# A change to a kernel

A Trainium2 kernel in Tile. Each change is traced through the code before it is run; then its result is given, and at the end why.

## The inputs

From the reference program:

~~~python
D_MODEL = 2048
BATCH = 1
SEQ = 1024
DEPTH = 1
F32 = jnp.float32
HEAD_DIM = 64
GROUP_WIDTH = D_MODEL // 4
D_MIX = 4 * GROUP_WIDTH
CONV_WIDTH = 3
RWKV_HEADS = GROUP_WIDTH // HEAD_DIM
RWKV_DECAY_RANK = 96
RWKV_A_RANK = 96
RWKV_GATE_RANK = 128
RWKV_GN_EPS = 64e-5
ATT_HEADS = GROUP_WIDTH // HEAD_DIM
ATT_KV_HEADS = max(1, ATT_HEADS // 4)
WINDOW = 128
ATT_BLOCK = 128
N_BUCKETS = 32
NEG_INF = -1e30
S5_CH = 16
S5_GROUPS = GROUP_WIDTH // S5_CH
S5_STATE = 64
N_EXPERT_GROUPS = 4
EXPERTS_PER_GROUP = 8
N_EXPERTS = N_EXPERT_GROUPS * EXPERTS_PER_GROUP
TOP_K = 2
D_EXPERT = D_MODEL // 4
MOE_BLOCK = 128
ALPHA = (2 * DEPTH) ** 0.25
BETA = (8 * DEPTH) ** -0.25
LN_EPS = 1e-5
RW_OFF = 3 * GROUP_WIDTH
RW_COLS = 3 * GROUP_WIDTH + RWKV_DECAY_RANK + RWKV_A_RANK + RWKV_GATE_RANK
ATT_OFF = RW_OFF + RW_COLS
ATT_Q = ATT_HEADS * HEAD_DIM
ATT_KV = ATT_KV_HEADS * HEAD_DIM
S5_OFF = ATT_OFF + ATT_Q + 2 * ATT_KV
N_IN = S5_OFF + GROUP_WIDTH
~~~

The reference program's inputs, by name, type and shape:

~~~text
x: float32 [1, 1024, 2048]
c: float32 [1, 2048]
w_ada: float32 [1, 2048, 12288]
b_ada: float32 [1, 12288]
ln_g: float32 [1, 2, 2048]
ln_b: float32 [1, 2, 2048]
w_in: float32 [1, 2048, 4672]
w_out: float32 [1, 2048, 2048]
conv_w: float32 [1, 3, 512]
rwkv_mu: float32 [1, 1856]
rwkv_w0: float32 [1, 512]
rwkv_w2: float32 [1, 96, 512]
rwkv_a0: float32 [1, 512]
rwkv_a2: float32 [1, 96, 512]
rwkv_g2: float32 [1, 128, 512]
rwkv_kk: float32 [1, 512]
rwkv_ka: float32 [1, 512]
rwkv_rk: float32 [1, 8, 64]
rwkv_gn_g: float32 [1, 512]
rwkv_gn_b: float32 [1, 512]
attn_sinks: float32 [1, 8]
rel_bias: float32 [32, 8]
s5_lambda_re: float32 [1, 32, 64]
s5_lambda_im: float32 [1, 32, 64]
s5_log_dt: float32 [1, 32]
s5_b_re: float32 [1, 32, 64, 16]
s5_b_im: float32 [1, 32, 64, 16]
s5_c_re: float32 [1, 32, 16, 64]
s5_c_im: float32 [1, 32, 16, 64]
s5_d: float32 [1, 32, 16]
s5_glu_w: float32 [1, 512, 512]
s5_glu_b: float32 [1, 512]
router_group_w: float32 [1, 2048, 4]
router_group_b: float32 [1, 4]
router_expert_w: float32 [1, 2048, 32]
router_expert_b: float32 [1, 32]
moe_w1: float32 [1, 32, 2048, 512]
moe_w3: float32 [1, 32, 2048, 512]
moe_w2: float32 [1, 32, 512, 2048]
~~~

## The kernel

This version passes the check below. Parts that the changes do not touch are left out, as marked.

~~~python
import math
from contextlib import ExitStack
import numpy as np
import concourse.bass as bass
import concourse.tile as tile
from concourse import mybir
from concourse.bass import ds
F32 = mybir.dt.float32
F32R = mybir.dt.float32r
I32 = mybir.dt.int32
AF = mybir.ActivationFunctionType
ALU = mybir.AluOpType
# ... lines 13 to 15 left out
D = 2048
S = 1024
HT = 512
# ... lines 19 to 22 left out
NCH = HT // 64
NEG = -1e30
NE, ND = 32, 15
NS = 3
# ... lines 27 to 40 left out
def _units():
    rkv = lambda j, i: ("rkv"[j] + str(i), RW + 512 * j + 128 * i, 128)
# ... lines 43 to 49 left out
UNITS = _units()
PT = {}
for _u in UNITS[:-1]:
    for _t in _u:
        PT[_t[0]] = len(PT)
def _perm():
    idx = []
    for u in UNITS:
        for _, c0, w in u:
# ... lines 59 to 61 left out
VEC = {}
# ... lines 63 to 65 left out
        VEC[name] = len(rows)
# ... lines 67 to 77 left out
NV = len(VROWS)
# ... lines 79 to 114 left out
    at, cols, n = {}, [], 0
    for k, v in d.items():
        v = np.asarray(v, np.float32).reshape(128, -1)
        at[k] = (n, v.shape[1])
# ... lines 119 to 124 left out
class K:
    def __init__(s, tc, io):
        s.tc, s.nc, s.io = tc, tc.nc, io
# ... lines 128 to 130 left out
        s.fill, s.debt, s.done = None, 0.0, set()
    def ps(s, tag, shape=(128, 512)):
        return s.psum.tile(list(shape), F32, name=tag, tag=tag, bufs=s.psb[tag])
    def mm(s, *a, **k):
        return s.pinned(s.nc.tensor.matmul(*a, **k))
    def tr(s, *a, **k):
        return s.pinned(s.nc.tensor.transpose(*a, **k))
# ... lines 138 to 141 left out
    def hop(s, us):
        s.debt += us
        while s.fill and s.debt > 0 and s.pump():
            pass
    def pump(s):
        c = next(s.fill, 0)
# ... lines 148 to 152 left out
                s.fill = None
        return c
    def need(s, *keys):
        for k in keys:
            while k not in s.done:
# ... lines 158 to 165 stand in the diff
        return s.M.tile([128, n], F32, name="t4", tag="t4", bufs=s.n4)
    def t8(s, n=2048):
        return s.M.tile([128, n], F32, name="t8", tag="t8", bufs=s.n8)
    def ev(s):
        return s.EV.tile([128, 512], F32, name="ev", tag="ev", bufs=s.nev)
    def vc(s, name, i=0):
        j = VEC[name] + i
        return s.vecs[:, j:j + 1]
# ... lines 174 to 187 left out
    def run(s, out):
        tc, nc, io = s.tc, s.nc, s.io
        dr = s.dram = s.pool("dram", space=DRAM)
        s.hB_d = dr.tile([KT, 128, HT], F32, name="hB_d")
        s.pT_d = dr.tile([len(PT), 128, 2 + S], F32, name="pT_d")
        s.yT_d = dr.tile([KT, 128, S], F32, name="yT_d")
        s.ys_d = dr.tile([4, 128, S], F32, name="ys_d")
# ... lines 195 to 197 left out
        s.F2_d = dr.tile([128, 8, 384], F32, name="F2_d")
        s.s5_tab = dr.tile([8, 128, 7, 512], F32, name="s5_tab")
# ... lines 200 to 207 left out
        s.vecs = cp.tile([128, NV], F32, name="vecs")
# ... lines 209 to 212 left out
        wp = s.W = tc.tile_pool(name="W", bufs=1)
        s.W = wp.__enter__()
        s.startup_and_mix()
        with tc.tile_pool(name="RT", bufs=1, side=s.R) as s.RT, tc.tile_pool(name="ps2", bufs=1, space=PSUM) as s.psum:
# ... lines 217 to 222 left out
            with tc.tile_pool(name="RT2", bufs=1, side=s.R) as P:
# ... lines 224 to 228 left out
    def wraw(s, src, i, kn):
        width = src.shape[1]
        raw = s.W.tile([128, 512], F32, name="wraw", tag="wraw", bufs=s.nwr)
# ... lines 232 to 234 left out
    def wsplit(s, raw, v):
        hi = s.W.tile([128, 512], F32R, name="whi", tag="whi", bufs=s.nws)
        lo = s.W.tile([128, 512], F32R, name="wlo", tag="wlo", bufs=s.nws)
# ... lines 238 to 262 left out
    def mm3(s, out, a, b, start, stop):
        mm = s.mm
        mm(out, a[0], b[0], start=start, stop=False)
        mm(out, a[0], b[1], start=False, stop=False)
        mm(out, a[1], b[0], start=False, stop=stop)
# ... lines 268 to 273 left out
    def unit(s, ws, ui, half):
        u = UNITS[ui]
        s5 = u[0][0] == "s5"
# ... lines 277 to 279 left out
        while k < KT:
            hi, lo = next(ws)
# ... lines 282 to 306 left out
    def load_k(s, src, col0, k):
        raw = s.W.tile([128, 512], F32, name="wraw", tag="wraw", bufs=s.nwr)
# ... lines 309 to 314 left out
        for half, ui in jobs:
# ... lines 316 to 328 left out
    def pl(s, name, half, n=128):
        t = s.tp()
        s.nc.sync.dma_start(t[:n, 62:576], s.pT_d[PT[name], :n, HT * half:HT * half + HT + 2])
        return t
# ... lines 333 to 338 left out
    def startup(s, P):
        nc, io, c = s.nc, s.io, s.c
# ... lines 341 to 349 left out
                pt = s.ps("tp")
# ... lines 351 to 354 left out
        first = UNITS[0] + UNITS[1] + UNITS[2]
# ... lines 356 to 359 left out
        for k2 in range(KT // 2):
            accm = []
            for j in range(2):
                a, ap = [P.tile([128, 256], F32, name="acm", tag="acm", bufs=4) for _ in range(2)]
                for q in range(2):
# ... lines 365 to 371 left out
                    E = nc.gpsimd
# ... lines 373 to 379 left out
            pm = s.ps("tp")
# ... lines 381 to 389 left out
            for kk in range(2):
# ... lines 391 to 394 left out
                for j, (a, wj) in enumerate(cols):
                    hi, lo = ws[a >= 448]
# ... lines 397 to 409 left out
                pt = s.ps("rwB")
# ... lines 411 to 422 left out
    def mod_part(s, ci):
        nc, io, E = s.nc, s.io, s.nc.gpsimd
        col = 2 * D + 512 * ci
        a = s.mt()
        for k in range(KT):
            w = s.mt()
            nc.sync.dma_start(w, io["w_ada"][128 * k:128 * k + 128, col:col + 512])
            E.tensor_tensor(w if k else a, w, s.cs[:, k:k + 1].to_broadcast([128, 512]), op=ALU.mult)
            if k:
                E.tensor_tensor(a, a, w, op=ALU.add)
        nc.sync.dma_start(s.ma_d[ci], a)
    def mod_row(s, out, ci, tmp, ps):
        nc = s.nc
        a, b = tmp
        nc.sync.dma_start(a, s.ma_d[ci])
        nc.sync.dma_start(b, s.io["b_ada"][0:1, 2 * D + 512 * ci:2 * D + 512 * ci + 512].to_broadcast([128, 512]))
        s.mm(ps, s.c["ones"], a, start=True, stop=True)
        nc.vector.scalar_tensor_tensor(out, ps, 0.0 if ci // 4 == 1 else 1.0, b, op0=ALU.add, op1=ALU.add)
    def emit(s, tile_, half, ap):
# ... lines 442 to 504 stand in the diff
        V.tensor_mul(BK[:, :, 0], v3(kk), v3(Di))
        V.tensor_scalar(a, a, -1.0, s.vc("ka", hp), op0=ALU.add, op1=ALU.mult)
# ... lines 507 to 513 stand in the diff
        G = s.t4().rearrange("p (q h t) -> p q h t", h=2, t=128)
        for g in range(NCH // 4):
            pms = [s.ps("rwB") for h in range(2)]
            for x in range(4):
                ch = 4 * g + 2 * (x % 2) + x // 2
                for h in range(2):
                    sl = slice(64 * h, 64 * h + 64)
                    s.mm(pms[h][:, x * 128:(x + 1) * 128], BK[sl, ch].rearrange("p a t -> p (a t)"),
                                     AR[sl, :, ch], start=True, stop=True)
            for h in range(2):
                pv = pms[h].rearrange("p (e x a t) -> p e x a t", e=2, x=2, a=2)
                hs = slice(4 * g + h, 4 * g + h + 3, 2)
# ... lines 526 to 531 stand in the diff
                              NA[32 * blk:32 * blk + 32].rearrange("p e x t -> p (e x) t")[:, :, 32 * blk:32 * blk + 32])
# ... lines 533 to 542 stand in the diff
            for x in range(4):
                s.tr(pt[:, x * 128:(x + 1) * 128], BK[:, 4 * g + 2 * (x % 2) + x // 2].rearrange("p a t -> p (a t)"), c["ident"])
            nc.scalar.copy(RB[:, :, 4 * g:4 * g + 4, 64:128], pt.rearrange("p (e x t) -> p e x t", e=2, t=64))
            pt = s.ps("rwB")
            for x in range(4):
                ch = 4 * g + 2 * (x % 2) + x // 2
                s.tr(pt[:, x * 128:(x + 1) * 128], vp[:, 64 * ch:64 * ch + 128], c["ident"])
            nc.scalar.copy(WV[64:128, :, 4 * g:4 * g + 4], pt[64:128].rearrange("p (e x t) -> p e x t", e=2, t=64))
            s.hop(0.6)
        pt = s.ps("rwB")
        for q in range(NCH // 2):
            s.tr(pt[:, q * 128:(q + 1) * 128], AR[:, 0, 2 * q:2 * q + 2].rearrange("p c t -> p (c t)"), c["ident"])
        nc.scalar.copy(G[:, :, :, 0:64], pt.rearrange("p (q h t) -> p q h t", h=2, t=64))
        s.hop(0.5)
        pk = s.ps("rwB")
        for ch in range(NCH):
            e = ch % 2
            for h in range(2):
# ... lines 561 to 566 stand in the diff
        tv = s.LO.tile([128, 8, 32], F32, name="tv", tag="tv", bufs=1)
        for t in range(1, 32):
# ... lines 569 to 574 stand in the diff
        nc.scalar.copy(XN, X.rearrange("p j t -> p t j"))
        xt_d = s.dram.tile([2 * NCH, 2, 4, 8, 32], F32, name="xt_d", tag="xt_d", bufs=2)
        xn_d = s.dram.tile([4, 2 * NCH, 2, 32, 8], F32, name="xn_d", tag="xn_d", bufs=2)
        for q in range(4):
            nc.sync.dma_start(xt_d[:, :, q].rearrange("x b j t -> (x b) (j t)"), X[32 * q:32 * q + 32].rearrange("p j t -> p (j t)"))
        nc.sync.dma_start(xn_d.rearrange("q x b t j -> (q x b) (t j)"), XN.rearrange("p t j -> p (t j)"))
        XT = s.t2().rearrange("p (x t) -> p x t", t=64)
        V.memset(XT, 0.0)
        xt = xt_d.rearrange("(e x) b q j t -> e b (q j) x t", e=2)
        for e in range(2):
            for b in range(2):
                nc.sync.dma_start(XT[64 * e + 32 * b:64 * e + 32 * b + 32, :, 32 * b:32 * b + 32], xt[e, b])
# ... lines 587 to 593 stand in the diff
            e = ch % 2
            for h in range(2):
                ix = (ch // 2) * 2 + h
                s.mm(pq[64 * e + 32:64 * e + 64, ix * 32:ix * 32 + 32], NA[0:32, e, ix, 32:64], X1[0:32, :, e * NCH + ix], start=True, stop=True)
        Q = s.t2(256).rearrange("p (x j) -> p x j", j=32)
        px = s.ps("rwB")
        for e in range(2):
            w = slice(64 * e + 32, 64 * e + 64)
            V.tensor_copy(Q[w], pq[w, 0:32 * NCH].rearrange("p (x j) -> p x j", j=32))
        s.hop(1)
        for e in range(2):
            w = slice(64 * e + 32, 64 * e + 64)
            for ix in range(NCH):
# ... lines 607 to 611 left out
        for g in range(NCH // 4):
            for e in range(2):
                pa = s.ps("rwB")
# ... lines 615 to 617 left out
                pv = pa[0:64].rearrange("p (x a t) -> p x a t", x=4, a=2)
                nc.scalar.copy(XA[0:64, e, 4 * g:4 * g + 4], pv[:, :, 0])
                V.tensor_copy(WV[0:64, e, 4 * g:4 * g + 4], pv[:, :, 1])
        PT = s.t2().rearrange("p (c t) -> p c t", t=64)
        R = AR[:, 1]
        for g in range(NCH // 4):
            pp = s.ps("rwB")
# ... lines 625 to 629 left out
            pv = pp.rearrange("p (x a t) -> p x a t", x=4, a=2)
            V.tensor_add(R[:, 4 * g:4 * g + 4], R[:, 4 * g:4 * g + 4], pv[:, :, 0])
            V.tensor_add(PT[:, 4 * g:4 * g + 4], pv[:, :, 1], c["eye2"][:, None, :].to_broadcast([128, 4, 64]))
        py = s.ps("rwA")
        St = s.St[hp]
        for ch in range(NCH):
            pS = s.ps("rwS", (128, 64))
            e = ch % 2
            for h in range(2):
                sl = slice(64 * h, 64 * h + 64)
                x = (ch // 2) * 2 + h
                s.mm(py[sl, ch * 64:ch * 64 + 64], WV[:, e, x], RB[:, e, x, 0:64], start=True, stop=False)
                s.mm(py[sl, ch * 64:ch * 64 + 64], St[sl], R[sl, ch], start=False, stop=True)
# ... lines 643 to 666 stand in the diff
        nc, V = s.nc, s.nc.vector
        nc.scalar.activation(r, x, AF.Ln)
        nc.scalar.activation(r, r, AF.Exp, scale=-0.5)
        V.tensor_mul(x, x, r)
        V.scalar_tensor_tensor(x, x, -0.5, r, op0=ALU.mult, op1=ALU.mult)
# ... lines 672 to 687 stand in the diff
        rb = s.ev()
        nc.sync.dma_start(rb[0:32, 0:8], s.io["rel_bias"])
        nc.gpsimd.memset(rb[32:33, 0:8], NEG)
        oh = s.ev()
        nc.sync.dma_start(oh[0:33, 0:384], s.io["oh"][0:33])
        pf = s.ps("rwA")
        s.mm(pf[0:8, 0:384], rb[0:33, 0:8], oh[0:33, 0:384], start=True, stop=True)
# ... lines 695 to 697 left out
        nc.sync.dma_start(s.F2_d, s.F_d[None].to_broadcast([128, 8, 384]))
    def at_kv(s, half):
        nc = s.nc
        kT, vt, av = s.t4(), s.t4()[:, 0:640].rearrange("p (b d) -> p b d", b=5), s.t4()
# ... lines 702 to 722 stand in the diff
            Sc = [s.t4().rearrange("p (h j) -> p h j", h=4) for _ in range(2)]
            for i in range(2):
                pss = [s.ps("rwB") for _ in range(2)]
                for y in range(2):
                    for kv in range(2):
                        sl = slice(64 * kv, 64 * kv + 64)
                        s.mm(pss[kv][:, y * nk:y * nk + nk], q[2 * i + y][sl, 64 + b * 128:64 + b * 128 + 128],
                                         kT[sl, b * 128 + k0:b * 128 + 256], start=True, stop=True)
                for kv in range(2):
                    V.scalar_tensor_tensor(Sc[kv][:, 2 * i:2 * i + 2, k0:], pss[kv][:, 0:2 * nk].rearrange("p (y j) -> p y j", y=2),
                                           0.125, bias[:, 4 * kv + 2 * i:4 * kv + 2 * i + 2, k0:], op0=ALU.mult, op1=ALU.add)
                s.hop(1.2)
            return k0, Sc
        def rest(b, k0, Sc):
            sm = s.LO.tile([128, 8, 5], F32, name="sm", tag="sm", bufs=2)
            mx, nm, es, rs, rc = [sm[:, :, i] for i in range(5)]
# ... lines 739 to 741 left out
            V.tensor_scalar(nm, mx, -1.0, None, op0=ALU.mult)
            V.tensor_sub(es, s.sinks, mx)
            nc.scalar.activation(es, es, AF.Exp)
            for h in range(8):
                o = Sc[h // 4][:, h % 4, k0:]
                nc.scalar.activation(o, o, AF.Exp, bias=sm[:, h, 1:2], accum_out=sm[:, h, 3:4])
            V.tensor_add(rc, rs, es)
            V.reciprocal(rc, rc)
            for h in range(8):
                o = Sc[h // 4][:, h % 4, k0:]
                V.tensor_scalar(o, o, sm[:, h, 4:5], None, op0=ALU.mult)
            s.hop(5)
# ... lines 754 to 759 stand in the diff
                    for h in range(4):
                        s.tr(pt[:, h * 128:h * 128 + 128], Sc[kv][:, h, kb * 128:kb * 128 + 128], c["ident"])
                    PT = s.t2()
                    if kb:
# ... lines 764 to 776 stand in the diff
    def s5_exp(s, x, n, P):
        V = s.nc.vector
        s.s5n += 1
        k, r, y = [P.tile([128, n], F32, name=f"e{s.s5n}_{i}") for i in range(3)]
# ... lines 781 to 790 left out
        V.tensor_scalar(y, y, 1.0, None, op0=ALU.add)
        V.tensor_scalar(ki, k, 127.0, 8388608.0, op0=ALU.add, op1=ALU.mult)
        V.tensor_mul(y, y, ki.bitcast(F32))
        return y
    def s5_params(s, P, keep):
        nc, c, io, V = s.nc, s.c, s.io, s.nc.vector
# ... lines 797 to 800 left out
        def kp(*sh):
# ... lines 802 to 813 left out
        s.rho = kp(32)
# ... lines 815 to 827 left out
        nc.scalar.activation(s.uR, th, AF.Sin, scale=0.5)
# ... lines 829 to 836 left out
        t1, t2 = t(32), t(32)
# ... lines 838 to 845 left out
        sg = c["sgn"]
# ... lines 847 to 868 left out
        V.tensor_scalar(zi, zi, sg, None, op0=ALU.mult)
    def s5_tables(s, gb):
        nc, c, io, V = s.nc, s.c, s.io, s.nc.vector
        E = nc.gpsimd
# ... lines 873 to 878 left out
        F, W, X = f4(), f4(), f4()
        b1, b2, c1, c2, bS, bW, cm, w1 = [par[:, i] for i in range(8)]
        for i, nm in enumerate(("s5_b1", "s5_b2", "s5_c1", "s5_c2")):
# ... lines 882 to 890 left out
        def prod(out, p1, q1, p2, q2, op):
            pb = lambda p: p[:, :, gs].rearrange("p m g -> p g m")[:, :, :, None].to_broadcast([128, 4, 8, 16])
# ... lines 893 to 898 left out
        def rest():
            for src, k in ((F, 0), (W, 1)):
                pt = s.ps("rwB")
                for x in range(4):
                    s.tr(pt[:, x * 128:x * 128 + 128], src[:, x].rearrange("p m c -> p (m c)"), c["ident"])
                T = s.ev().rearrange("p (x q) -> p x q", x=4)
                nc.scalar.copy(T, pt.rearrange("p (x q) -> p x q", x=4))
                put(k, T)
            pt = s.ps("rwB")
# ... lines 908 to 912 left out
            pt = s.ps("rwB")
            for tau in range(8):
                s.mm(pt[:, 64 * tau:64 * tau + 64], c["iw"][:, 112 - 16 * tau:240 - 16 * tau], kt, start=True, stop=True)
            T = s.ev()
            nc.scalar.copy(T.rearrange("p (g t c) -> p t g c", g=4, c=16), pt.rearrange("p (t g c) -> p t g c", t=8, c=16))
            put(6, T.rearrange("p (g q) -> p g q", g=4))
        H, Hs = f4(), f4()
# ... lines 920 to 924 left out
        C, Sx = flat(f4()), flat(f4())
        E.memset(C[:, :, 0:1], 1.0)
        E.memset(Sx[:, :, 0:1], 0.0)
        Xf = X.rearrange("p g m c -> p g (m c)")
        for i in range(7):
            m = 1 << i
            r = s.uR[:, i + 1, gs][:, :, None].to_broadcast([128, 4, m])
            q = s.uI[:, i + 1, gs][:, :, None].to_broadcast([128, 4, m])
            E.tensor_tensor(C[:, :, m:2 * m], C[:, :, 0:m], r, op=ALU.mult)
            E.tensor_tensor(Xf[:, :, 0:m], Sx[:, :, 0:m], q, op=ALU.mult)
            E.tensor_tensor(C[:, :, m:2 * m], C[:, :, m:2 * m], Xf[:, :, 0:m], op=ALU.subtract)
            E.tensor_tensor(Sx[:, :, m:2 * m], Sx[:, :, 0:m], r, op=ALU.mult)
            E.tensor_tensor(Xf[:, :, 0:m], C[:, :, 0:m], q, op=ALU.mult)
            E.tensor_tensor(Sx[:, :, m:2 * m], Sx[:, :, m:2 * m], Xf[:, :, 0:m], op=ALU.add)
        E.tensor_scalar(Sx, Sx, c["sgn"], -1.0, op0=ALU.mult, op1=ALU.mult)
# ... lines 940 to 1014 stand in the diff
        yf = []
        for k in range(4):
# ... lines 1017 to 1032 stand in the diff
        tc, nc, io = s.tc, s.nc, s.io
        s.ucol = [0]
        for u in UNITS:
            s.ucol.append(s.ucol[-1] + sum(w for _, _, w in u))
        s.h = {}
        s.nev = 3
        with tc.tile_pool(name="EV", bufs=1, side=s.R) as s.EV:
            with tc.tile_pool(name="start", bufs=1, side=s.R) as P, tc.tile_pool(name="ps0", bufs=1, space=PSUM) as s.psum:
                s.psb = {"acc": 6, "tp": 2}
                s.startup(P)
            s.np, s.n2, s.n4, s.n8 = 6, 9, 6, 2
            with tc.tile_pool(name="LO", bufs=1, side=s.R) as s.LO:
                mix = s.LO.tile([128, MIX.shape[1]], F32, name="mix")
# ... lines 1046 to 1050 left out
                with tc.tile_pool(name="M", bufs=1, side=s.R) as s.M, tc.tile_pool(name="ps1", bufs=1, space=PSUM) as s.psum:
                    s.psb = {"acc": 4, "rwA": 1, "rwB": 2, "rwS": 1}
                    s.mixers()
    def mixers(s):
        nc, io = s.nc, s.io
# ... lines 1056 to 1058 left out
        s.lw = []
        for nm, n in (("rwkv_w2", 96), ("rwkv_a2", 96), ("rwkv_g2", 128)):
# ... lines 1061 to 1072 left out
        s.hsrc = {1: (s.hB_d, 0), "a": (s.yT_d, 0), "b": (s.yT_d, HT)}
# ... lines 1074 to 1076 left out
        P, Q = [], []
        for gb in range(8):
            P.append(lambda gb=gb: (rests.pop(gb - 1)() if gb else 0, rests.update({gb: s.s5_tables(gb)})))
        P.append(lambda: rests.pop(7)())
        for ci in range(16):
            P.append(lambda ci=ci: s.mod_part(ci))
        for i in range(4, 8):
            Q.append(lambda i=i: rests.update({"n": s.norm_b(i)}))
# ... lines 1085 to 1119 stand in the diff
    def out_cols(s, ws, half, acc):
        for k in range(KT):
            hi, lo = next(ws)
            hh, hl = s.hk(half, k)
            for j in range(4):
                sl = slice(128 * j, 128 * j + 128)
                s.mm3(acc[j], (hh[:, sl], hl[:, sl]), (hi[:, 0], lo[:, 0]), k == 0, k == KT - 1)
                yield MM3
    def out_a(s, ws):
        nc, V = s.nc, s.nc.vector
        for n in range(4):
            ns = slice(512 * n, 512 * n + 512)
            g = s.mt()
# ... lines 1133 to 1142 left out
    def out_and_route(s):
        tc, nc, io, c, V = s.tc, s.nc, s.io, s.c, s.nc.vector
        with tc.tile_pool(name="O", bufs=1, side=s.R) as O:
# ... lines 1146 to 1154 left out
                    s.mod_row(t[:, 512 * q:512 * q + 512], 4 * i + q, tmp, s.ps("tp"))
# ... lines 1156 to 1180 left out
            def rows(i, r, st):
# ... lines 1182 to 1200 left out
                def logits():
                    pl = s.ps("lg")
                    hTs = []
                    def tr(q):
                        pt = s.ps("tp")
                        for x in range(4):
                            s.tr(pt[:, x * 128:x * 128 + 128], h[:, 128 * (4 * q + x):128 * (4 * q + x) + 128], c["ident"])
                        hT = O.tile([128, 512], F32, name="hT", tag="hT", bufs=2)
                        nc.scalar.copy(hT, pt)
                        hTs.append(hT)
# ... lines 1211 to 1241 left out
    def route(s, hf):
        nc, c, V, L = s.nc, s.c, s.nc.vector, s.L[:, 4 * hf:4 * hf + 4]
        T = 4
# ... lines 1245 to 1259 left out
        gl = L[:, :, 0:4]
# ... lines 1261 to 1266 left out
        V.tensor_reduce(gv, ge, axis=AX.X, op=ALU.add)
# ... lines 1268 to 1282 left out
        M = t(T, 4, 8)
# ... lines 1284 to 1296 left out
        V.tensor_tensor(pos, pp[:, 0:128].rearrange("p (i e) -> p i e", i=T), c["first"][:, None, :].to_broadcast([128, T, 32]), op=ALU.add)
# ... lines 1298 to 1302 left out
        V.tensor_scalar(q, d, 1.0, None, op0=ALU.add)
# ... lines 1304 to 1329 left out
        c, V = s.c, s.nc.vector
# ... lines 1331 to 1340 left out
        V.tensor_reduce(nb, gt, axis=AX.X, op=ALU.add)
        V.scalar_tensor_tensor(odd, nd, -2.0, nb, op0=ALU.mult, op1=ALU.add)
        V.memset(one, 1.0)
        V.tensor_tensor_scan(cd, one, nd, 0.0, op0=ALU.mult, op1=ALU.add)
        V.tensor_tensor_scan(co, one, odd, 0.0, op0=ALU.mult, op1=ALU.add)
        tab, le, x1, x2 = t(4), t(32), t(32), t(3)
        jd = c["tok"][:, 0:1]
        V.tensor_scalar(le, cd, jd, None, op0=ALU.is_le)
# ... lines 1349 to 1380 left out
    def ex_w(s, src):
        nc = s.nc
        r = s.raw[s.ahead.pop(0) if s.ahead else s.ex_raw(src)]
        hi, lo = s.parts[s.pi % len(s.parts)]
# ... lines 1385 to 1392 left out
            pt = s.ps("tp")
# ... lines 1394 to 1398 left out
    def ex_h(s, u, q, j):
        hi, lo = s.ex_w(u["w"][j][512 * q:512 * q + 512])
# ... lines 1401 to 1414 left out
            pt = s.ps("tp")
# ... lines 1416 to 1422 left out
    def ex_y(s, u):
        nc, P = s.nc, s.EP
        yo = [P.tile([128, 2048], F32, name="yo", tag="yo", bufs=2) for _ in u["a"]]
        for i in range(4):
            hi, lo = s.ex_w(u["w"][2][:, 512 * i:512 * i + 512])
            for (ah, al), lst, o in zip(u["at"], u["lst"], yo):
                py = s.ps("y")
# ... lines 1430 to 1486 left out
    def experts(s, nd, nb):
        tc = s.tc
        s.un = s.bn = s.ri = s.pi = 0
        s.ahead = []
# ... lines 1491 to 1511 left out
        def pairs(p, u, prev):
            with tc.If(nd > p) as more:
                us = [u]
# ... lines 1515 to 1518 left out
                last = prev
                for v, nxt in zip(us[:-1], us[1:]):
                    s.ex_unit(v, nxt, last)
                    last = v
# ... lines 1523 to 1528 left out
        b0 = []
        pairs(0, u, None)
        def singles(i, u, prev):
            with tc.If(nb > i) as more:
                nxt = s.ex_new(False, 32 + NS * ND + i + 1, (1 - u["sets"][0],)) if i < NE - 1 else None
# ... lines 1534 to 1551 left out
        s.ahead, s.ri = [4, 5, 6, 7], 0
        singles(0, b0[-1], None)
    def experts_and_end(s, out):
        tc, nc, io, V = s.tc, s.nc, s.io, s.nc.vector
        s.f = [io["moe_w" + x].rearrange("e k n -> (e k) n") for x in "132"]
        with ExitStack() as st:
# ... lines 1558 to 1560 left out
            P = s.EP
# ... lines 1562 to 1566 left out
            s.raw = [s.ER.tile([128, D], F32, name=f"raw{i}") for i in range(8)]
# ... lines 1568 to 1574 left out
                s.mod_row(s.g2[:, 512 * q:512 * q + 512], 12 + q, (tmp[:, 0:512], tmp[:, 512:1024]), s.ps("tp"))
# ... lines 1576 to 1586 left out
            for i, x1 in enumerate(x1s):
# ... lines 1588 to 1594 left out
                if i % 2:
                    nm = P.tile([128, 1], F32, name="nm", tag="nm", bufs=2)
# ... lines 1597 to 1611 left out
def arrays(inp):
    C = np.ascontiguousarray
# ... lines 1614 to 1639 left out
def kernel(**inputs):
# ... lines 1641 to 1645 left out
    io = {k: nc.dram_tensor("in_" + k, v.shape, F32, kind="ExternalInput").ap() for k, v in arr.items()}
# ... lines 1647 to 1651 left out
~~~

## The check

Each version is built for the chip and then run in the instruction-level simulator with its race detector on. The run must end, and the outputs must be finite and agree with the reference within bounds. A version can fail by a data race, a semaphore race, a deadlock, NaN or inf, wrong values, a read of memory that it has not written, or a refusal by the build. The simulator fills memory that was never written with NaN and refuses most reads of bytes that still belong to an earlier tile. Tile gives a tile its slot at its first write; tiles of one tag take their slots in the order in which the code first writes them, while other ready work may be reordered; a deadlock over slots is found when the kernel is built.

## Change 1, to the kernel above

~~~diff
--- before.py
+++ after.py
@@ -158,8 +158,8 @@
                 assert s.pump(), k
     def t2(s, n=512):
         return s.M.tile([128, n], F32, name="t2", tag="t2", bufs=s.n2)
-    def mt(s):
-        return s.M.tile([128, 512], F32, name="mw", tag="mw", bufs=6)
+    def mt(s, n=512):
+        return s.M.tile([128, 514], F32, name="mw", tag="mw", bufs=6)[:, 0:n]
     def tp(s):
         return s.M.tile([128, 576], F32, name="tp", tag="tp", bufs=s.np)
     def t4(s, n=1024):
@@ -442,63 +442,67 @@
         s.nc.sync.dma_start(s.yT_d[tile_, :, HT * half:HT * half + HT], ap)
         if half == 0:
             s.nys += 1
-    def shift(s, name, idx, n, half, out=None):
+    def shift(s, t, idx, n, out=None, d=None):
         nc = s.nc
-        t = s.pl(name, half, n)
-        d = s.t2()
+        d = s.t2() if d is None else d
         nc.vector.tensor_sub(d[:n], t[:n, 63:575], t[:n, 64:576])
         out = t[:n, 64:576] if out is None else out
         nc.vector.scalar_tensor_tensor(out, d[:n], s.vc("mu", idx)[:n], t[:n, 64:576], op0=ALU.mult, op1=ALU.add)
-        return t
+    def sigmoid(s, out, x, bias=0.0):
+        s.nc.scalar.activation(out, x, AF.Tanh, bias=bias, scale=0.5)
+        s.nc.vector.tensor_scalar(out, out, 0.5, 0.5, op0=ALU.mult, op1=ALU.add)
     def rw_lora(s, half):
         nc = s.nc
         s.lo = [s.LO.tile([128, HT], F32, name=f"lo{i}", tag=f"lo{i}", bufs=1) for i in range(3)]
         s.need(*((nm, half) for nm in ("lw", "la", "lg")))
         for i, (nm, n) in enumerate((("lw", 96), ("la", 96), ("lg", 128))):
-            s.shift(nm, 12 + i, n, half, s.lo[i][:n])
+            s.shift(s.pl(nm, half, n), 12 + i, n, s.lo[i][:n])
         nc.scalar.activation(s.lo[0][:96], s.lo[0][:96], AF.Tanh)
-        nc.scalar.activation(s.lo[2], s.lo[2], AF.Sigmoid)
-    def rwkv(s, half, hp):
-        nc, c, V, E = s.nc, s.c, s.nc.vector, s.nc.gpsimd
+        s.sigmoid(s.lo[2], s.lo[2])
+    def rw_load(s, half, hp):
+        s.need(*((x + str(hp), half) for x in "rkv"))
+        return {"half": half, "hp": hp, "raw": [s.pl(x + str(hp), half) for x in "rkv"]}
+    def rw_prep(s, u):
+        nc, c, V = s.nc, s.c, s.nc.vector
+        hp, lo = u["hp"], s.lo
         T = lambda: s.t2()[:, 0:HT]
         v3 = lambda t: t.rearrange("p (c t) -> p c t", t=64)
-        s.need(*((x + str(hp), half) for x in "rkv"))
-        r, k0 = [s.shift("rk"[j] + str(hp), 4 * j + hp, 128, half)[:, 64:576] for j in range(2)]
-        vp = s.shift("v" + str(hp), 8 + hp, 128, half)
-        V.memset(vp[:, 0:64], 0.0)
-        v = vp[:, 64:576]
+        rp, kp, vp = u["raw"]
         sig, a = T(), T()
-        for i, (dst, b) in enumerate(((sig, "w0"), (a, "a0"))):
-            pl = s.ps("rwA")
-            s.mm(pl, s.lw[i][:96, hp * 128:hp * 128 + 128], s.lo[i][:96], start=True, stop=True)
-            nc.scalar.activation(dst, pl, AF.Sigmoid, bias=s.vc(b, hp))
-            s.hop(4)
+        for i, dst in enumerate((sig, a)):
+            pl = s.ps("rwB")
+            s.mm(pl, s.lw[i][:96, hp * 128:hp * 128 + 128], lo[i][:96], start=True, stop=True)
+            s.sigmoid(dst, pl, s.halfb[:, 4 * i + hp:4 * i + hp + 1])
+            if i == 0:
+                kk, sq, Dx, Dt = T(), T(), T(), T()
+                s.shift(kp, 4 + hp, 128, d=kk)
+                k0 = kp[:, 64:576]
+                V.tensor_scalar(kk, k0, s.vc("kk", hp), None, op0=ALU.mult)
+                nc.scalar.activation(sq, kk, AF.Square)
+            yield
         cum = T()
         V.tensor_tensor_scan(cum, s.reset, sig, 0.0, op0=ALU.mult, op1=ALU.add)
-        Dx = T()
         V.tensor_sub(Dx, cum, sig)
         nc.scalar.activation(Dx, Dx, AF.Exp, scale=-CDEC)
-        Dt = T()
         nc.scalar.activation(Dt, cum, AF.Exp, scale=-CDEC)
         Di = cum
         nc.scalar.activation(Di, cum, AF.Exp, scale=CDEC)
-        DC = s.LO.tile([128, NCH], F32, name="DC", tag="DC", bufs=2)
+        DC = u["DC"] = s.LO.tile([128, NCH], F32, name="DC", tag="DC", bufs=2)
         V.tensor_copy(DC, v3(Dt)[:, :, 63])
-        kk = T()
-        V.tensor_scalar(kk, k0, s.vc("kk", hp), None, op0=ALU.mult)
-        sq = T()
-        nc.scalar.activation(sq, kk, AF.Square)
-        s.hop(1)
-        s.side()
-        pq = s.ps("rwA")
+        yield
+        pq = s.ps("rwB")
         s.mm(pq, c["bones"], sq, start=True, stop=True)
         V.tensor_scalar(sq, pq, 1e-24, None, op0=ALU.max)
-        s.mul_rsqrt(kk, sq, T())
-        s.hop(4)
-        ARf = s.t4()
-        BKf = s.t4()
-        AR = ARf.rearrange("p (a c t) -> p a c t", a=2, t=64)
-        BK = BKf.rearrange("p (c a t) -> p c a t", a=2, t=64)
+        s.mul_rsqrt(kk, sq, sig)
+        s.shift(rp, hp, 128, d=sig)
+        r = u["r"] = rp[:, 64:576]
+        s.shift(vp, 8 + hp, 128, d=sq)
+        V.memset(vp[:, 0:64], 0.0)
+        u["v"] = vp
+        yield
+        u["ARf"], u["BKf"] = s.t4(), s.t4()
+        AR = u["AR"] = u["ARf"].rearrange("p (a c t) -> p a c t", a=2, t=64)
+        BK = u["BK"] = u["BKf"].rearrange("p (c a t) -> p c a t", a=2, t=64)
         V.scalar_tensor_tensor(AR[:, 0], v3(kk), -1.0, v3(Dx), op0=ALU.mult, op1=ALU.mult)
         V.tensor_mul(AR[:, 1], v3(r), v3(Dt))
         V.tensor_mul(kk, kk, a)
@@ -507,7 +511,19 @@
         V.scalar_tensor_tensor(k0, a, 1.0, k0, op0=ALU.add, op1=ALU.mult)
         V.tensor_mul(BK[:, :, 1], v3(k0), v3(Di))
         V.scalar_tensor_tensor(r, r, s.vc("rk", hp), k0, op0=ALU.mult, op1=ALU.mult)
-        s.hop(6)
+    def step(s):
+        if s.nxt and next(s.nxt, 0) == 0:
+            s.nxt = None
+    def post(s):
+        if s.last and next(s.last, 0) == 0:
+            s.last = None
+    def rw_core(s, u, follow):
+        nc, c, V, E = s.nc, s.c, s.nc.vector, s.nc.gpsimd
+        T = lambda: s.t2()[:, 0:HT]
+        half, hp, r, AR, BK, vp, DC = [u[k] for k in ("half", "hp", "r", "AR", "BK", "v", "DC")]
+        v = vp[:, 64:576]
+        s.post()
+        s.hop(8)
         NA = s.t4().rearrange("p (e x t) -> p e x t", e=2, t=64)
         RB = s.t8().rearrange("p (e x t) -> p e x t", e=2, t=128)
         WV = s.t4().rearrange("p (e x t) -> p e x t", e=2, t=64)
@@ -526,6 +542,8 @@
                 V.tensor_mul(NA[:, :, hs], pv[:, :, :, 0], c["mstrict"][:, None, None, :].to_broadcast([128, 2, 2, 64]))
                 V.tensor_mul(RB[:, :, hs, 0:64], pv[:, :, :, 1], c["mincl"][:, None, None, :].to_broadcast([128, 2, 2, 64]))
             s.hop(1)
+            if g == 0:
+                s.post()
         nt_d = s.dram.tile([2 * NCH, 2, 32, 32], F32, name="nt_d", tag="nt_d", bufs=2)
         for blk in range(2):
             nc.sync.dma_start(nt_d[:, blk].rearrange("x i t -> i x t"),
@@ -533,10 +551,6 @@
         NT = s.t4().rearrange("p (i t) -> p i t", t=32)
         for q in range(4):
             nc.sync.dma_start(NT[32 * q:32 * q + 32].rearrange("p i t -> p (i t)"), nt_d.rearrange("x b i t -> (x b) (i t)"))
-        pb = s.ps("rwA")
-        s.mm(pb, c["bones"], r, start=True, stop=True)
-        bonus = T()
-        V.tensor_mul(bonus, pb, v)
         s.side()
         for g in range(NCH // 4):
             pt = s.ps("rwB")
@@ -561,6 +575,7 @@
                 ix = (ch // 2) * 2 + h
                 s.mm(pk[64 * e:64 * e + 64, ix * 64:ix * 64 + 64], NA[64:128, e, ix], WV[64:128, e, ix], start=True, stop=True)
         nc.scalar.copy(G[:, :, :, 64:128], pk.rearrange("p (q h t) -> p q h t", h=2, t=64))
+        s.post()
         X = s.t2(256).rearrange("p (j t) -> p j t", t=32)
         nc.scalar.copy(X.rearrange("p j t -> p (j t)"), c["xinit"])
         V.memset(NT.rearrange("p i t -> p (i t)")[:, 0:1024:33], 1.0)
@@ -569,6 +584,12 @@
             V.tensor_tensor(tv[:, :, 0:t + 1], X[:, :, 0:t + 1], NT[:, 0:t + 1, t][:, None, :].to_broadcast([128, 8, t + 1]), op=ALU.mult)
             V.tensor_reduce(X[:, :, t], tv[:, :, 0:t + 1], axis=AX.X, op=ALU.add)
             s.hop(0.8)
+            if t == 8:
+                pb = s.ps("rwA")
+                s.mm(pb, c["bones"], r, start=True, stop=True)
+                bonus = T()
+                V.tensor_mul(bonus, pb, v)
+                s.nxt = follow()
             if t == 16:
                 s.side()
         XN = s.t2(256).rearrange("p (t j) -> p t j", t=32)
@@ -587,7 +608,7 @@
         X1 = s.t2().rearrange("p (q x j) -> p q x j", q=4, j=8)
         for q in range(4):
             nc.sync.dma_start(X1[0:32, q], xn_d[q, :, 0].rearrange("x t j -> t x j"))
-        s.hop(4)
+        s.hop(6)
         s.side()
         pq = s.ps("rwB")
         for ch in range(NCH):
@@ -643,24 +664,33 @@
                 s.mm(pS[sl], RB[:, e, x, 64:128], WV[:, e, x], start=True, stop=False)
                 s.mm(pS[sl], PT[sl, ch], St[sl], start=False, stop=True)
             V.tensor_scalar(St, pS, DC[:, ch:ch + 1], None, op0=ALU.mult)
+            s.step()
             s.hop(0.35)
-        y = T()
+        s.last = s.rw_post(u, py, bonus)
+        s.post()
+        while s.nxt:
+            s.step()
+    def rw_post(s, u, py, bonus):
+        nc, c, V = s.nc, s.c, s.nc.vector
+        half, hp, lo = u["half"], u["hp"], s.lo
+        y = s.t2()
         nc.scalar.copy(y, py)
-        s.hop(1)
+        yield
         pm = s.ps("rwA")
         s.mm(pm, c["bmean"], y, start=True, stop=True)
         V.tensor_sub(y, y, pm)
-        sq = T()
+        sq = s.t2()
         nc.scalar.activation(sq, y, AF.Square)
-        pg = s.ps("rwB")
-        s.mm(pg, s.lw[2][:, hp * 128:hp * 128 + 128], s.lo[2], start=True, stop=True)
-        s.hop(1)
+        yield
         pv = s.ps("rwA")
         s.mm(pv, c["bmean"], sq, start=True, stop=True)
         V.tensor_scalar(sq, pv, 64e-5, None, op0=ALU.add)
-        s.mul_rsqrt(y, sq, T())
+        s.mul_rsqrt(y, sq, s.t2())
         V.tensor_scalar(y, y, s.vc("gng", hp), s.vc("gnb", hp), op0=ALU.mult, op1=ALU.add)
         V.tensor_add(y, y, bonus)
+        yield
+        pg = s.ps("rwA")
+        s.mm(pg, s.lw[2][:, hp * 128:hp * 128 + 128], lo[2], start=True, stop=True)
         V.tensor_mul(y, y, pg)
         s.emit(4 + hp, half, y)
     def mul_rsqrt(s, y, x, r):
@@ -672,16 +702,16 @@
         V.tensor_mul(y, y, r)
         V.scalar_tensor_tensor(y, x, 1.5, y, op0=ALU.add, op1=ALU.mult)
     def conv(s, half, i):
-        V = s.nc.vector
-        s.need(*((x + str(i), half) for x in "bch"))
-        b, cg, h = [s.pl(x + str(i), half) for x in "bch"]
-        z = cg
-        V.tensor_mul(z[:, 62:576], cg[:, 62:576], h[:, 62:576])
-        y = s.t2()
-        V.tensor_scalar(y, z[:, 62:574], s.vc("conv", i), None, op0=ALU.mult)
-        V.scalar_tensor_tensor(y, z[:, 63:575], s.vc("conv", 4 + i), y, op0=ALU.mult, op1=ALU.add)
-        V.scalar_tensor_tensor(y, z[:, 64:576], s.vc("conv", 8 + i), y, op0=ALU.mult, op1=ALU.add)
-        V.tensor_mul(y, y, b[:, 64:576])
+        nc, V = s.nc, s.nc.vector
+        b, z, h = [s.mt(514) for _ in "bch"]
+        for t, x in zip((b, z, h), "bch"):
+            nc.sync.dma_start(t, s.pT_d[PT[x + str(i)], :, HT * half:HT * half + HT + 2])
+        V.tensor_mul(z, z, h)
+        y = h[:, 0:512]
+        V.tensor_scalar(y, z[:, 0:512], s.vc("conv", i), None, op0=ALU.mult)
+        V.scalar_tensor_tensor(y, z[:, 1:513], s.vc("conv", 4 + i), y, op0=ALU.mult, op1=ALU.add)
+        V.scalar_tensor_tensor(y, z[:, 2:514], s.vc("conv", 8 + i), y, op0=ALU.mult, op1=ALU.add)
+        V.tensor_mul(y, y, b[:, 2:514])
         s.emit(i, half, y)
     def bias_rows(s):
         nc = s.nc
@@ -702,21 +732,29 @@
         c0 = 128 * half
         for t, nm in ((kT, "ak"), (av, "av")):
             nc.sync.dma_start(t[:, 128 - c0:640], s.pT_d[PT[nm], :, 2 + HT * half - c0:2 + HT * half + HT])
+        return kT, vt, av
+    def at_prep(s, half, u):
+        vt, av = u[1:3]
+        yield
+        yield
         for b0, b1 in ((1 - half, 3), (3, 5)):
             pv = s.ps("rwB")
             for b in range(b0, b1):
                 s.tr(pv[:, (b - b0) * 128:(b - b0) * 128 + 128], av[:, b * 128:b * 128 + 128], s.c["ident"])
-            nc.scalar.copy(vt[:, b0:b1], pv[:, 0:128 * (b1 - b0)].rearrange("p (b d) -> p b d", d=128))
-        return kT, vt
-    def attention(s, half):
-        nc, c, V = s.nc, s.c, s.nc.vector
+            s.nc.scalar.copy(vt[:, b0:b1], pv[:, 0:128 * (b1 - b0)].rearrange("p (b d) -> p b d", d=128))
+            yield
+    def at_load(s, half):
         s.need(*((x, half) for x in ("ak", "av", "q0", "q1", "q2", "q3")))
-        kT, vt = s.at_kv(half)
+        kv = s.at_kv(half)
         q = [s.pl("q" + str(i), half) for i in range(4)]
         bias = s.t8().rearrange("p (h j) -> p h j", h=8)
-        nc.sync.dma_start(bias, bass.AP(tensor=s.F2_d.tensor, offset=s.F2_d.offset + 127, ap=[[8 * 384 - 1, 128], [384, 8], [1, 256]]))
+        s.nc.sync.dma_start(bias, bass.AP(tensor=s.F2_d.tensor, offset=s.F2_d.offset + 127, ap=[[8 * 384 - 1, 128], [384, 8], [1, 256]]))
+        return *kv, q, bias
+    def attention(s, half, u, follow):
+        nc, c, V = s.nc, s.c, s.nc.vector
+        kT, vt, _, q, bias = u
+        s.post()
         yo = [s.t2() for _ in range(4)]
-        s.hop(10)
         def scores(b):
             k0 = 128 if half == 0 and b == 0 else 0
             nk = 256 - k0
@@ -754,6 +792,10 @@
             s.side()
             po = s.ps("rwA")
             kbs = range(1 if k0 else 0, 2)
+            todo = []
+            def pv():
+                kv, kb, PT = todo.pop(0)
+                s.mm(po[64 * kv:64 * kv + 64], vt[:, b + kb, 64 * kv:64 * kv + 64], PT, start=kb == kbs[0], stop=kb == 1)
             for kv in range(2):
                 for kb in kbs:
                     pt = s.ps("rwB")
@@ -764,13 +806,20 @@
                         nc.scalar.copy(PT, pt)
                     else:
                         V.tensor_copy(PT, pt)
-                    s.hop(1.8)
-                    s.mm(po[64 * kv:64 * kv + 64], vt[:, b + kb, 64 * kv:64 * kv + 64], PT, start=kb == kbs[0], stop=kb == 1)
+                    todo.append((kv, kb, PT))
+                    if len(todo) > 1:
+                        s.hop(0.5)
+                        pv()
+            s.hop(0.8)
+            pv()
             for i in range(4):
                 nc.scalar.copy(yo[i][:, b * 128:b * 128 + 128], po[:, i * 128:i * 128 + 128])
         nxt = scores(0)
         for b in range(4):
             cur, nxt = nxt, scores(b + 1) if b < 3 else None
+            s.post()
+            if b == 3 and follow:
+                follow()
             rest(b, *cur)
         for i in range(4):
             s.emit(8 + i, half, yo[i])
@@ -940,75 +989,100 @@
         put(2, C)
         put(3, Sx)
         return rest
-    def s5_run(s, ct):
-        nc, c, io, V, E = s.nc, s.c, s.io, s.nc.vector, s.nc.gpsimd
+    def s5_load(s, gq):
+        nc, io = s.nc, s.io
+        v4 = lambda p: p.rearrange("p (x q) -> p x q", x=4)
         uv = s.u_d.rearrange("(j t) c -> j t c", t=8)
+        U = s.t2().rearrange("p (t c) -> p t c", c=64)
+        nc.sync.dma_start(U, uv[:, :, 64 * gq:64 * gq + 64])
+        db = s.LO.tile([128, 64], F32, name="db", tag="db", bufs=2)
+        nc.sync.dma_start(db, io["s5_d"][0:1, 64 * gq:64 * gq + 64].to_broadcast([128, 64]))
+        tabs = []
+        for k in range(3):
+            t = s.t4()
+            nc.sync.dma_start(t, s.s5_tab[gq, :, 2 * k:2 * k + 2].rearrange("p k q -> p (k q)"))
+            tabs += [v4(t[:, 0:512]), v4(t[:, 512:1024])]
+        Tz = v4(s.tp()[:, 0:512])
+        nc.sync.dma_start(Tz, v4(s.s5_tab[gq, :, 6]))
+        return {"gq": gq, "U": U, "db": db, "tabs": tabs, "Tz": Tz}
+    def s5_in(s, u, Y):
+        nc, c, V = s.nc, s.c, s.nc.vector
         v4 = lambda p: p.rearrange("p (x q) -> p x q", x=4)
-        H2 = lambda: v4(s.t2())
-        Y = s.t4().rearrange("p (t c) -> p t c", c=128)
-        for gh in range(2):
-            gq = 2 * ct + gh
-            pairs = []
-            for k in range(3):
-                t = s.t4()
-                nc.sync.dma_start(t, s.s5_tab[gq, :, 2 * k:2 * k + 2].rearrange("p k q -> p (k q)"))
-                pairs += [v4(t[:, 0:512]), v4(t[:, 512:1024])]
-            G, Gs, C, Sn, H, Hs = pairs
-            Tz = H2()
-            nc.sync.dma_start(Tz, v4(s.s5_tab[gq, :, 6]))
-            U = s.t2().rearrange("p (t c) -> p t c", c=64)
-            nc.sync.dma_start(U, uv[:, :, 64 * gq:64 * gq + 64])
-            db = s.LO.tile([128, 64], F32, name="db", tag="db", bufs=2)
-            nc.sync.dma_start(db, io["s5_d"][0:1, 64 * gq:64 * gq + 64].to_broadcast([128, 64]))
-            V.tensor_tensor(Y[:, :, 64 * gh:64 * gh + 64], U, db[:, None, :].to_broadcast([128, 8, 64]), op=ALU.mult)
-            s.hop(3)
-            Uc = H2()
-            Uv = U.rearrange("p t (g c) -> p g t c", c=16)
-            nc.scalar.copy(Uc.rearrange("p x (t c) -> p x t c", c=16), Uv)
-            pu = s.ps("rwB")
-            for x in range(4):
-                s.tr(pu[:, x * 128:x * 128 + 128], Uc[:, x], c["ident"])
-            Ut = H2()
-            nc.scalar.copy(Ut, v4(pu))
-            s.hop(2)
-            p1, p2 = s.ps("rwB"), s.ps("rwB")
-            for x in range(4):
-                s.mm(p1[:, x * 128:x * 128 + 128], G[:, x], Ut[:, x], start=True, stop=True)
-                s.mm(p2[:, x * 128:x * 128 + 128], Gs[:, x], Ut[:, x], start=True, stop=True)
-            py = s.ps("rwA")
-            for x in range(4):
-                s.mm(py[:, x * 128:x * 128 + 128], Ut[:, x], Tz[:, x], start=x == 0, stop=False)
-            s.hop(8)
-            s.side()
-            W, W2 = H2(), H2()
-            V.tensor_mul(W, v4(p1), C)
-            V.tensor_mul(W2, v4(p2), Sn)
-            V.tensor_add(W, W, W2)
-            Z = W2
-            for x in range(4):
-                V.tensor_tensor_scan(Z[:, x], s.rho[:, 4 * gq + x:4 * gq + x + 1].to_broadcast([128, 128]), W[:, x], 0.0, op0=ALU.mult, op1=ALU.add)
-            Y1, Y2 = [s.tp()[:, 0:516].rearrange("p (x q) -> p x q", x=4) for _ in range(2)]
-            V.memset(Y1[:, :, 0:1], 0.0)
-            V.memset(Y2[:, :, 0:1], 0.0)
-            V.tensor_mul(Y1[:, :, 1:], Z, C)
-            V.tensor_mul(Y2[:, :, 1:], Z, Sn)
-            for x in range(4):
-                o = py[:, x * 128:x * 128 + 128]
-                s.mm(o, Y1[:, x, 0:128], H[:, x], start=False, stop=False)
-                s.mm(o, Y2[:, x, 0:128], Hs[:, x], start=False, stop=x == 3)
-            pyv = py.rearrange("p (x t c) -> p x t c", x=4, c=16)
-            Yv = Y[:, :, 64 * gh:64 * gh + 64].rearrange("p t (g c) -> p g t c", c=16)
-            for x in range(4):
-                V.tensor_add(Yv[:, x], Yv[:, x], pyv[:, x])
-        nc.scalar.activation(Y, Y, AF.Gelu_apprx_tanh)
-        s.hop(4)
-        yt = s.t4().rearrange("p (j t) -> p j t", t=8)
+        U, gh = u["U"], u["gq"] % 2
+        V.tensor_tensor(Y[:, :, 64 * gh:64 * gh + 64], U, u["db"][:, None, :].to_broadcast([128, 8, 64]), op=ALU.mult)
+        Uc = v4(s.t2())
+        nc.scalar.copy(Uc.rearrange("p x (t c) -> p x t c", c=16), U.rearrange("p t (g c) -> p g t c", c=16))
+        pu = s.ps("rwB")
+        for x in range(4):
+            s.tr(pu[:, x * 128:x * 128 + 128], Uc[:, x], c["ident"])
+        Ut = u["Ut"] = v4(s.t2())
+        nc.scalar.copy(Ut, v4(pu))
+        s.hop(1)
+        p = u["p"] = s.ps("rwB"), s.ps("rwB")
+        for x in range(4):
+            for i in range(2):
+                s.mm(p[i][:, x * 128:x * 128 + 128], u["tabs"][i][:, x], Ut[:, x], start=True, stop=True)
+    def s5_mid(s, u):
+        V, gq = s.nc.vector, u["gq"]
+        v4 = lambda p: p.rearrange("p (x q) -> p x q", x=4)
+        C, Sn = u["tabs"][2:4]
+        W, Z = v4(s.t2()), v4(s.t2())
+        V.tensor_mul(W, v4(u["p"][0]), C)
+        V.tensor_mul(Z, v4(u["p"][1]), Sn)
+        V.tensor_add(W, W, Z)
+        for x in range(4):
+            V.tensor_tensor_scan(Z[:, x], s.rho[:, 4 * gq + x:4 * gq + x + 1].to_broadcast([128, 128]), W[:, x], 0.0, op0=ALU.mult, op1=ALU.add)
+        u["Y"] = []
+        for m in (C, Sn):
+            y = s.tp()[:, 0:516].rearrange("p (x q) -> p x q", x=4)
+            V.memset(y[:, :, 0:1], 0.0)
+            V.tensor_mul(y[:, :, 1:], Z, m)
+            u["Y"].append(y)
+    def s5_out(s, u, Y):
+        V, gh = s.nc.vector, u["gq"] % 2
+        H, Hs = u["tabs"][4:6]
+        py = s.ps("rwA")
+        for x in range(4):
+            o = py[:, x * 128:x * 128 + 128]
+            s.mm(o, u["Ut"][:, x], u["Tz"][:, x], start=x == 0, stop=False)
+            s.mm(o, u["Y"][0][:, x, 0:128], H[:, x], start=False, stop=False)
+            s.mm(o, u["Y"][1][:, x, 0:128], Hs[:, x], start=False, stop=x == 3)
+        pyv = py.rearrange("p (x t c) -> p x t c", x=4, c=16)
+        Yv = Y[:, :, 64 * gh:64 * gh + 64].rearrange("p t (g c) -> p g t c", c=16)
+        for x in range(4):
+            V.tensor_add(Yv[:, x], Yv[:, x], pyv[:, x])
+    def s5_end(s, ct, Y):
+        nc = s.nc
+        yt = s.t8()[:, 0:1024].rearrange("p (j t) -> p j t", t=8)
         for tq in range(2):
             pt = s.ps("rwB")
             for x in range(4):
-                s.tr(pt[:, x * 128:x * 128 + 128], Y[:, 4 * tq + x], c["ident"])
+                s.tr(pt[:, x * 128:x * 128 + 128], Y[:, 4 * tq + x], s.c["ident"])
             nc.scalar.copy(yt[:, :, 4 * tq:4 * tq + 4].rearrange("p j x -> p x j"), pt.rearrange("p (x j) -> p x j", x=4))
         nc.sync.dma_start(s.ys_d[ct], yt.rearrange("p j t -> p (j t)"))
+    def s5(s, u):
+        Y = {}
+        def into(u):
+            ct = u["gq"] // 2
+            if ct not in Y:
+                Y[ct] = s.t8()[:, 0:1024].rearrange("p (t c) -> p t c", c=128)
+            s.s5_in(u, Y[ct])
+        into(u)
+        for gq in range(8):
+            s.s5_mid(u)
+            v = s.s5_load(gq + 1) if gq < 7 else None
+            s.hop(3)
+            if v:
+                into(v)
+            s.hop(3)
+            s.side()
+            s.s5_out(u, Y[gq // 2])
+            if gq % 2:
+                y = Y.pop(gq // 2)
+                s.nc.scalar.activation(y, y, AF.Gelu_apprx_tanh)
+                s.hop(2)
+                s.s5_end(gq // 2, y)
+            u = v
     def s5_gate(s, half):
         nc, io, V = s.nc, s.io, s.nc.vector
         hs = slice(HT * half, HT * half + HT)
@@ -1017,16 +1091,16 @@
             y = s.t2()
             nc.sync.dma_start(y, s.ys_d[k, :, hs])
             yf.append(y)
-        s.hop(10)
+        yield
         for n in range(4):
-            gl = s.t2().rearrange("p (k n) -> p k n", k=4)
+            gl = s.tp()[:, 0:512].rearrange("p (k n) -> p k n", k=4)
             nc.sync.dma_start(gl, io["s5_glu_w"][:, 128 * n:128 * n + 128].rearrange("(k p) n -> p k n", p=128))
+            yield
             pg = s.ps("rwA")
             for k in range(4):
                 s.mm(pg, gl[:, k], yf[k], start=k == 0, stop=k == 3)
             sg = s.t2()
-            nc.scalar.activation(sg, pg, AF.Sigmoid, bias=s.vc("glub", n))
-            s.hop(1)
+            s.sigmoid(sg, pg, s.halfb[:, 8 + n:9 + n])
             V.tensor_mul(sg, sg, yf[n])
             s.emit(12 + n, half, sg)
     def startup_and_mix(s):
@@ -1085,35 +1159,68 @@
             Q += [lambda: None]
             Q.append(lambda: rests.pop("n")())
         Q.insert(2, s.bias_rows)
+        s.halfb = s.LO.tile([128, 12], F32, name="halfb")
+        for i, nm in enumerate(("w0", "a0", "glub")):
+            nc.vector.tensor_scalar(s.halfb[:, 4 * i:4 * i + 4], s.vecs[:, VEC[nm]:VEC[nm] + 4], 0.5, None, op0=ALU.mult)
         s.todo = [P, Q]
+        s.convs = [(half, i) for half in range(2) for i in range(4)]
+        s.nxt = s.last = None
         s.pin = True
         s.fill = s.fills()
         s.side()
-        s.hop(34)
+        s.hop(20)
+        s.rw_lora(0)
+        u = s.rw_load(0, 0)
+        s.hop(6)
+        for _ in s.rw_prep(u):
+            s.hop(4)
         for half in range(2):
-            s.rw_lora(half)
+            us = []
+            def ahead(hp):
+                if hp < 3:
+                    us.append(s.rw_load(half, hp + 1))
+                    return s.rw_prep(us[0])
+                us.append(s.at_load(half))
+                return s.at_prep(half, us[0])
             for hp in range(4):
+                s.rw_core(u, lambda: ahead(hp))
+                u = us.pop()
+            if half:
+                s.attention(half, u, None)
+                continue
+            first = []
+            def tables():
+                s.need(("s5", 1))
+                first.append(s.s5_load(0))
+            s.attention(half, u, tables)
+            s.s5(first[0])
+            gates = [s.s5_gate(hf) for hf in range(2)]
+            next(gates[0])
+            s.rw_lora(1)
+            for _ in gates[0]:
+                s.hop(1.5)
+            u = s.rw_load(1, 0)
+            prep = s.rw_prep(u)
+            for _ in gates[1]:
+                next(prep, 0)
+                s.hop(1.5)
+            for _ in prep:
                 s.hop(4)
-                s.rwkv(half, hp)
-            s.attention(half)
-            for i in range(4):
-                s.conv(half, i)
-            if half == 0:
-                s.need(("s5", 1))
-                s.hop(20)
-                for ct in range(4):
-                    s.s5_run(ct)
-                for hf in range(2):
-                    s.s5_gate(hf)
+        while s.last:
+            s.post()
         while any(s.todo):
             s.side()
         while s.fill:
             s.pump()
+        while s.convs:
+            s.conv(*s.convs.pop(0))
         s.pin = False
     def side(s):
         for t in s.todo:
             if t:
                 t.pop(0)()
+        if s.convs and all((x + str(s.convs[0][1]), s.convs[0][0]) in s.done for x in "bch"):
+            s.conv(*s.convs.pop(0))
     def odescs(s, n):
         src = s.io["w_out"][:, 512 * n:512 * n + 512]
         return [(src, k, 1) for k in range(KT)]
~~~

### Trace

1. The hunks in order.
- `mt` becomes a 514-wide tile (tag mw, 6 slots), sliced to n.
- `shift` takes a loaded tile and an optional scratch `d`; `sigmoid` is built from Tanh.
- `rwkv` splits into `rw_load` (three tp tiles), the generator `rw_prep` (tags t2, t4, rwB), `rw_core`, and the generator `rw_post` (t2, rwA).
- `pb` and `bonus` move to t == 8, followed by `follow()`; `s.step()` runs in the `ch` loop.
- `conv` loads into mw tiles and runs from `side`.
- Attention splits into `at_load`, `at_prep` and `attention`, with delayed `pv` calls.
- S5 splits into load, in, mid, out and end, with `Y` and `yt` in t8.
- `s5_gate` becomes a generator, with `gl` in tp.
- `mixers` adds `halfb` and interleaves all of this.

2. `mt` and `conv`. The loads bring columns HT*half to HT*half+513, the same 514 columns as `pl`. With z in columns 0..513, the taps `z[:, 0:512]`, `z[:, 1:513]`, `z[:, 2:514]` match the former 62, 63 and 64 offsets. `y = h[:, 0:512]` is written after `z` has consumed `h`. The growth is 48 bytes for mw and 48 for `halfb`, too small to sum.

3. `sigmoid`. 0.5*tanh(0.5x + 0.5b) + 0.5 equals the sigmoid of x + b. `halfb` columns 4*i+hp hold w0 and a0, and 8+n holds glub, all written before `rw_lora(0)`. Every operand is a legal Scalar or Vector engine operand.

4. Does `rw_prep` overwrite values still wanted? `sig` becomes scratch in `mul_rsqrt(kk, sq, sig)` after `V.tensor_sub(Dx, cum, sig)` has read it. `sq` becomes the scratch of the v shift after the rsqrt. `V.memset(vp[:, 0:64], 0.0)` follows the shift that reads column 63. Program order closes the values.

5. Do t2 slots suffice in the `ch` loop? n2 is 9. `bonus` and `PT` are live. The prep tiles are first written in the order sig, kk, sq (first next), a (second), cum, Dx, Dt (third). That makes 2 + 7 = 9, which fits exactly. Five nexts finish the prep within eight steps, and `y` of `rw_post` comes afterwards. The count closes with no slot spare, which makes other places that run a prep beside live t2 tiles worth counting.

6. tp and DC. At t == 8 `pb` and `bonus` come before `follow()`, so the old r, k and v tiles have had their last reads, and three or four new tp tiles fit in six. DC has two slots, for the current and the next.

7. t8 at `at_load`. RB is live while `bias` is written, two of two. If hidden work also held one, `bias` would only wait: its first reader is in attention, and RB is released in the `ch` loop without it.

8. S5 PSUM. `s5_in(v)` leaves two rwB tiles in `v["p"]`, and `s5_end` then asks for `pt`. Can those be freed? `s5_mid(v)`, Vector work that needs no later matmul, reads both. Both `pt` tiles then get slots, the transposes finish with Y0, and `yt` takes its t8 slot. t4 holds 3 + 3 = 6. This closes without a cycle.

9. Are the tables written before `s5_load(0)`? One side call in `mixers` and three per head pair give 13 before attention; the ninth item of P is `rests.pop(7)()`. That is early enough.

10. The transition to half 1. `gates[0]` is exhausted before `prep` starts, so its four `yf` tiles are free. Then:
`for _ in gates[1]:` / `next(prep, 0)`.
First trip: `gates[1]` loads `yf`, four t2 tiles, and yields. `prep` then writes sig, kk and sq. Live: 7.
Second trip: `gl` is loaded (tp). `prep` writes a. Live: 8.
Third trip: pg for n = 0, then sg0 as the ninth tile. sg0 goes out through `emit` and is freed. `gl` for n = 1 follows. `prep` then writes cum, the ninth again, and next Dx, the tenth.

11. Can any of the nine be released before Dx gets a slot?
- `sig` is read by `V.tensor_sub(Dx, cum, sig)` itself, so it stays.
- `cum` is read there too, and later serves as `Di`.
- `kk` and `a` are read in the last section, where AR multiplies `kk` by Dx and `a` follows.
- `sq` is last used as the scratch of the v shift, after `mul_rsqrt(kk, sq, sig)`. That call writes `sig`, which must follow Dx's read of it.
- `yf[0..3]` are all operands of `s.mm(pg, gl[:, k], yf[k], start=k == 0, stop=k == 3)` for n = 1, 2 and 3.

12. Could the gate run ahead and release `yf`? The matmuls for n = 1 can run into pg, tag rwA, which has one slot. Its reader is the Tanh into `sg`, a t2 tile whose first write comes in the code after Dx and Dt. Tiles of one tag get slots in that order, so sg1 waits behind Dx. While sg1 is unwritten, pg for n = 1 is not freed, pg for n = 2 cannot start, and the four `yf` tiles stay held. Reordering other ready work does not help.

13. Check of the count. n2 is set by the printed `s.np, s.n2, s.n4, s.n8 = 6, 9, 6, 2`. `y = s.t2()` for `yf`, `sg = s.t2()` and `T = lambda: s.t2()[:, 0:HT]` all use the tag. `shift` takes no further tile here, since `d` is passed. Assuming that no other t2 tile is live only helps the kernel, and it still needs ten with nine slots.

14. Remaining places. The half-0 post has one call at the core's end and five in attention, so `s.lo` is free before `rw_lora(1)` rewrites it. Convs of half 0 have the sides of the S5 loop available. How fills order their jobs is on lines left out, and nothing here rests on it.

15. Weighing. The one fault that holds on every schedule is the t2 cycle at the third trip of the `gates[1]` loop: Dx waits for a slot held by `yf` or the prep's own tiles, `yf` waits on sg1, and sg1 waits behind Dx. Such a cycle is found while the kernel is built, ahead of any numeric or race check. The forecast is a deadlock over slots.

Verdict before the run: it deadlocks (chance of passing: 6 in 100).

### Result

The version deadlocked.

~~~text
DeadlockException: Deadlock detected!
Tile whi_10031 (needed by I-10033, InstTensorCopy from kernel.py::238) is waiting for a slot of tag 'whi' (without tag= or offset=, a tile's tag is its name) of pool 'W' (bufs=3); all of that tag's slots are held by whi_9745, whi_9763, whi_9789.
Tile wraw_10065 (needed by I-10066, InstDMACopy from kernel.py::233) is waiting for a slot of tag 'wraw' (without tag= or offset=, a tile's tag is its name) of pool 'W' (bufs=4); all of that tag's slots are held by wraw_10029, wraw_10047, wraw_9761, wraw_9787.
Tile rwA_9876 (needed by I-9877, InstMatmult from kernel.py::135) is waiting for a slot of tag 'rwA' (without tag= or offset=, a tile's tag is its name) of pool 'ps1' (bufs=1); all of that tag's slots are held by rwA_9850.
Tile t2_9818 (needed by I-9844, InstTensorTensor from kernel.py::485) is waiting for a slot of tag 't2' (without tag= or offset=, a tile's tag is its name) of pool 'M' (bufs=9); all of that tag's slots are held by t2_9802, t2_9804, t2_9806, t2_9808, t2_9810, t2_9811, t2_9816, t2_9817, t2_9842.
If the tiles on a line above must be live at the same time, raise bufs= for their tag or give some of them another tag.
  line 1755, in kernel: with tile.TileContext(nc, **TCKW) as tc:
~~~

## Trying a fix

Steps 10 to 12 found it. `t2_9818` is `Dx`; its nine holders are four `yf`, `sig`, `a`, `kk`, `sq` and `cum` (`t2_9842`). `rwA_9876`, held by `rwA_9850`, is the blocked gate; the `whi` and `wraw` waits likely follow. The third prep step must wait for `gates[1]`.

~~~diff
--- before.py
+++ after.py
@@ -1202,6 +1202,7 @@
             u = s.rw_load(1, 0)
             prep = s.rw_prep(u)
-            for _ in gates[1]:
-                next(prep, 0)
+            for i, _ in enumerate(gates[1]):
+                if i < 2:
+                    next(prep, 0)
                 s.hop(1.5)
             for _ in prep:
~~~

Beside the gate only `sig`, `kk`, `sq` and `a` are written: four `yf`, these four and one `sg` make nine. Each later `sg` waits only for the previous one's store. `cum`, `Dx` and `Dt` follow the last `yf` read, seven in all. The count has no spare slot, and half 1, with its fills on lines left out, could still show a hidden fault; its cores and attention repeat half 0, which the message does not name. Chance of passing: 77 in 100.

The patched version passed the check.

The run confirms the repair: with `if i < 2:` the order is found and the outputs agree; it was not run on a chip. The patch cures the fault. It gives up the overlap of the third and later steps of `rw_prep` with `gates[1]`. "The third prep step must wait for `gates[1]`" holds for this repair only: another tag for some of the tiles, as the message proposes, might serve too.

## Why change 1 failed

The deciding rule is in the statement of the check: tiles of one tag are first written in the order in which the code writes them. The later `sg` comes in the code after `cum` and `Dx`, so `cum` takes the ninth slot and `sg` queues behind `Dx`, although only the write of that `sg` would let the gate go on and release `yf`. Before the change `s5_gate` ran to its end before the next `rwkv` wrote its tiles, so the first writes of the two sets in tag `t2` were not interleaved.

On a chip. The build stops while the instructions are being ordered, so no program exists and nothing reaches a chip.

The trace in hindsight. Steps 10 to 12 decided it, and the message bears them out. Step 14 names left-out lines (the order of the fill jobs) and says that nothing in it rests on them. The result settles step 13's doubt about other live `t2` tiles: the nine holders are the four `yf` and five of `rw_prep`. The trace did not foresee the `whi` and `wraw` lines. They need no second cause: the patched version passed with only the `prep` steps moved. Step 2's byte counts leave out padding: a tile's row is padded to a multiple of 32 bytes, so the six `mw` slots grow by 192 bytes per partition and `halfb` takes 64. The patched version was built with both, so its conclusion stands.

To carry over. When two pieces of work that draw on one slot tag are interleaved, count the tiles both hold at each first write, in the order of the code, and check whether any holder can be freed without a tile that queues behind the one waiting.
